# A change to a kernel

A Trainium2 kernel in raw Bass. Each change is traced through the code before it is run; then its result is given, and at the end why.

## The inputs

From the reference program:

~~~python
D_MODEL = 1024
BATCH = 1
SEQ = 256
DEPTH = 2
CHUNK = 64
Q_BLOCK = 128
HEAD_DIM = 64
EPS = 1e-6
NEG_INF = -1e30
A_HEADS = 8
A_KV_HEADS = 2
A_GROUP = A_HEADS // A_KV_HEADS
A_WINDOW = 128
A_WIN_CHUNKS = A_WINDOW // CHUNK
B_HEADS = 8
IDX_HEADS = 8
IDX_DIM = 32
TOPK_MAX = 256
C_HEADS = 8
C_Q_LORA = 384
C_KV_LORA = 256
C_NOPE = 64
C_ROPE = 32
C_V = 64
ROPE_BASE = 10000.0
NUM_BUCKETS = 32
MAX_DISTANCE = 128
N_BRANCH = 3
BRANCH_W = A_HEADS * HEAD_DIM
XA_HEADS = 4
XA_HEAD_DIM = D_MODEL // XA_HEADS
N_MEM = 256
D_FF = 3584
N_EXPERTS = 8
TOP_K_EXPERTS = 2
IN_SPLITS = (A_HEADS * HEAD_DIM, A_KV_HEADS * HEAD_DIM, A_KV_HEADS * HEAD_DIM,
             B_HEADS * HEAD_DIM, HEAD_DIM, HEAD_DIM,
             IDX_HEADS * IDX_DIM, IDX_DIM, IDX_HEADS,
             C_Q_LORA, C_KV_LORA, C_ROPE,
             N_BRANCH * D_MODEL)
IN_COLS = sum(IN_SPLITS)
kernel_name = "chunk_causal_hybrid_gated_mixers_moe"
~~~

The reference program's inputs, by name, type and shape:

~~~text
x: float32 [1, 256, 1024]
mem: float32 [1, 256, 1024]
rel_bias: float32 [32, 16]
norm_mix: float32 [2, 1024]
w_in: float32 [2, 1024, 5448]
sinks: float32 [2, 8]
mla_q_norm: float32 [2, 384]
mla_kv_norm: float32 [2, 256]
mla_w_uq: float32 [2, 384, 768]
mla_w_ukv: float32 [2, 256, 1024]
w_branch: float32 [2, 3, 512, 1024]
w_out: float32 [2, 1024, 1024]
norm_xa: float32 [2, 1024]
norm_mem: float32 [2, 1024]
xa_wq: float32 [2, 1024, 1024]
xa_wkv: float32 [2, 1024, 2048]
xa_wo: float32 [2, 1024, 1024]
norm_ffn: float32 [2, 1024]
ffn_w_gu: float32 [1, 1024, 7168]
ffn_w_down: float32 [1, 3584, 1024]
moe_w_router: float32 [1, 1024, 8]
moe_b_router: float32 [1, 8]
moe_w_gu: float32 [1, 8, 1024, 7168]
moe_w_down: float32 [1, 8, 3584, 1024]
final_norm: float32 [1024]
~~~

## The kernel

This version passes the check below. Parts that the changes do not touch are left out, as marked.

~~~python
from contextlib import ExitStack, contextmanager
import numpy as np
import concourse.bass as bass
from concourse import mybir
F32 = mybir.dt.float32
F32R = mybir.dt.float32r
I32 = mybir.dt.int32
ALU = mybir.AluOpType
ACT = mybir.ActivationFunctionType
AX = mybir.AxisListType
P = 128
S = 256
NT = S // P
D = 1024
KD = D // P
# ... lines 16 to 40 left out
C_IDENT, C_IOTA, C_TRI, C_ONES = 0, 128, 256, 384
C_COS, C_SIN, C_FLIP, N_CONST = 512, 544, 576, 704
# ... lines 43 to 63 left out
class Tally:
# ... lines 65 to 75 left out
    def mark(self, sem, *step, by=1):
        self.total[sem] += by
        self.last = (self.names[sem], self.total[sem], self.loop)
        if step:
            self.steps[step] = self.last
        return by
# ... lines 82 to 86 left out
    def at(self, *step):
        if self.known is None:
            return 1
        name, value, loop = self.known[0][step]
        if loop is None or loop != self.loop:
            return value
        return self.i * self.known[1][(loop, name)] + value
    @contextmanager
    def perhaps(self):
        after = dict(self.total)
        yield
        self.total = after
    def previous(self, *step):
        if self.known is None:
            return 1
        name, value, loop = self.known[0][step]
        per_trip = self.known[1][(loop, name)]
        return self.i * per_trip + (value - per_trip)
    def final(self, *step):
        if self.known is None:
            return 1
        name, value, loop = self.known[0][step]
        return value + (self.known[2][loop] - 1) * self.known[1][(loop, name)]
    @contextmanager
    def trips(self, eng, loop, n):
        before = dict(self.total)
# ... lines 113 to 117 left out
        for sem in self.total:
# ... lines 119 to 138 left out
def plan(w):
# ... lines 140 to 157 left out
    for l in range(DEPTH):
        w_in = w["w_in"][l]
        product(l, "PA", w_in, D, 0, 768)
        product(l, "PB", w_in, D, COL_B, 936)
        product(l, "PC", w_in, D, COL_C, 672, 336)
        product(l, "GA", w_in, D, COL_G, D)
        product(l, "UQ", w["mla_w_uq"][l], C_QL, 0, C_H * C_QK)
        product(l, "UKV", w["mla_w_ukv"][l], C_KVL, 0, C_H * (C_NOPE + C_V))
        product(l, "YA", w["w_branch"][l, 0], 512, 0, D)
        product(l, "GB", w_in, D, COL_G + D, D)
        product(l, "YB", w["w_branch"][l, 1], 512, 0, D)
        product(l, "GC", w_in, D, COL_G + 2 * D, D)
        product(l, "YC", w["w_branch"][l, 2], 512, 0, D)
        product(l, "WO", w["w_out"][l], D, 0, D)
        product(l, "XK", w["xa_wkv"][l], D, 0, D)
        product(l, "XQ", w["xa_wq"][l], D, 0, D)
        product(l, "XV", w["xa_wkv"][l], D, D, D)
        product(l, "XO", w["xa_wo"][l], D, 0, D)
# ... lines 176 to 179 left out
def mixer_stream(gu, down):
# ... lines 181 to 185 left out
    def down_units(col, width):
        for row in range(col, col + width, 256):
            out.append(("D", down, row, 2, 0, D))
# ... lines 189 to 195 left out
def trunk(nc, a, out, consts, onehot, known):
    with ExitStack() as ctx:
        tally = Tally(nc, ctx, known)
        mark, same, now, at, previous, final = tally.mark, tally.same, tally.now, tally.at, tally.previous, tally.final
# ... lines 200 to 202 left out
        def place(name, shape, dt=F32, offset=None):
            size = int(np.prod(shape[1:])) * 4
            if offset is None:
                offset = room[0]
                room[0] += (size + 31) // 32 * 32
            return nc.alloc_sbuf_tensor_at(name, shape, dt, offset=offset)
        whi = place("whi", [P, PIECE_SLOTS, PIECE], F32R)
        wlo = place("wlo", [P, PIECE_SLOTS, PIECE], F32R)
        hT_hi = place("hT_hi", [P, KD, S], F32R)
        hT_lo = place("hT_lo", [P, KD, S], F32R)
        region = room[0]
        room[0] += 72 * 1024 + 512
        x = place("x", [P, NT, D])
        h_at = room[0]
        h = place("h", [P, NT, D])
# ... lines 218 to 220 left out
        cst = place("cst", [P, N_CONST])
# ... lines 222 to 228 left out
        K1 = 1024
# ... lines 230 to 255 left out
        merged = place("merged", [P, NT, D], offset=region + 56 * K1 + 512)
        gate = place("gate", [P, NT, D], offset=region + 64 * K1 + 512)
        gain = [place(f"gain{i}", [P, D], offset=region + 64 * K1 + 512 + 4 * K1 * i) for i in range(2)]
        rope_tmp = place("rope_tmp", [P, 4, C_H * 16], offset=region + 28 * K1)
        bias_vec = place("bias_vec", [16, 384], offset=region + 4 * K1)
        y_out = place("y_out", [P, NT, D], offset=biasA_at)
        y_junk = place("y_junk", [P, NT, D], offset=biasA_at + 8 * K1)
# ... lines 263 to 265 left out
        hm = place("hm", [P, NT, D], offset=region)
        kX = place("kX", [P, NT, D], offset=region)
# ... lines 268 to 270 left out
        vX = place("vX", [P, NT, D], offset=region + 32 * K1)
        qXT = place("qXT", [P, KD, S], offset=region + 40 * K1)
        smX = place("smX", [P, NT, X_H, MEM], offset=region + 48 * K1)
        pTX = place("pTX", [P, NT, 2, X_H, P], offset=region + 56 * K1)
# ... lines 275 to 283 stand in the diff
        hidT_lo = place("hidT_lo", [P, 2, 4, P], F32R, offset=region + 23 * K1)
        hidw = place("hidw", [P, 2, WIDE], offset=region + 36 * K1)
        hidTw_hi = place("hidTw_hi", [P, 12, P], F32R, offset=region + 44 * K1)
# ... lines 287 to 292 stand in the diff
        r_lo = place("r_lo", [P, KD, E], F32R, offset=region + 29 * K1 + 512)
        r_bias = place("r_bias", [P, E], offset=region + 29 * K1 + 768)
        logits_T = place("logits_T", [E, S], offset=region + 35 * K1)
# ... lines 296 to 298 left out
        sem = tally.semaphore
        raw_loaded = [sem(f"raw{i}_loaded") for i in range(RAW_SLOTS)]
        gain_loaded = [sem(f"gain{i}_loaded") for i in range(2)]
        bank_full = [sem(f"bank{b}_full") for b in range(8)]
        act_freed = [sem(f"bank{b}_freed_by_act") for b in range(8)]
        dve_freed = [sem(f"bank{b}_freed_by_dve") for b in range(8)]
        freed = (act_freed, dve_freed)
# ... lines 306 to 310 left out
        expert_step = sem("expert_step")
# ... lines 312 to 326 left out
        piece_used = sem("piece_used")
# ... lines 328 to 335 left out
        rstd_ready = sem("rstd_ready")
        sinks_loaded = sem("sinks_loaded")
        squares_ready = sem("squares_ready")
# ... lines 339 to 344 stand in the diff
        y_normed = sem("y_normed")
        bias_dram = nc.dram_tensor("bias_by_difference", [16, 384], F32, kind="Internal")
        bank = [ctx.enter_context(nc.psum_tensor(f"bank{b}", [P, 512], F32)) for b in range(8)]
        ident = cst[:, C_IDENT:C_IDENT + P]
# ... lines 349 to 366 left out
        class Splitter:
            def __init__(self, eng, high):
                self.eng, self.high, self.next = eng, high, 0
            def one(self, p, unit, off, size):
                slot, ps = unit % RAW_SLOTS, p % PIECE_SLOTS
                src = raw[:, slot, off:off + size]
                if self.high:
                    if off == 0:
                        self.eng.wait_ge(raw_loaded[slot], at("raw", unit))
                    if p >= PIECE_SLOTS:
                        self.eng.wait_ge(piece_used, now(piece_used, p - PIECE_SLOTS + 1))
                    self.eng.activation(whi[:, ps, 0:size], src, ACT.Copy).then_inc(high_ready, mark(high_ready, "high", p))
                else:
                    self.eng.wait_ge(high_ready, now(high_ready, p + 1))
                    self.eng.tensor_tensor(wlo[:, ps, 0:size], src, whi[:, ps, 0:size].bitcast(F32),
                                           ALU.subtract).then_inc(low_ready, mark(low_ready, "low", p))
# ... lines 383 to 405 left out
        def summed(l, name, b, t):
            return bank_full[lin_bank(l, name, b, 0)] if t == 0 else piece_used
# ... lines 408 to 465 left out
        def fill(pe, b, reader):
            if tally.total[b, "act"]:
                pe.wait_ge(act_freed[b], now(act_freed[b], tally.total[b, "act"]))
            if tally.total[b, "dve"]:
                pe.wait_ge(dve_freed[b], now(dve_freed[b], tally.total[b, "dve"]))
            tally.total[b, reader] += 1
# ... lines 472 to 480 left out
        def dense_pe(pe, turn_rest, turn_next):
            def turn_hidden(g, ready):
                for t in range(NT):
                    pe.wait_ge(dve_freed[2 + t], ready[t])
                    fill(pe, t, "dve")
                    for i in range(4):
                        ins = pe.transpose(bank[t][:, i * P:(i + 1) * P], hid[:, t, i * P:(i + 1) * P], ident)
                    ins.then_inc(bank_full[t], mark(bank_full[t], g, "hid", t))
            def piece(p, jobs, half=None, hidden=None):
                pe.wait_ge(high_ready, at("high", p))
# ... lines 491 to 512 left out
                ins.then_inc(piece_used, mark(piece_used, "used", p))
# ... lines 514 to 517 left out
            def gate_up_first(g, p):
                for b0, reader in ((0, "act"), (2, "dve")):
                    for t in range(NT):
                        fill(pe, b0 + t, reader)
# ... lines 522 to 527 left out
            def gate_up(g, p, between):
                for b0, reader in ((0, "act"), (2, "dve")):
                    for t in range(NT):
                        fill(pe, b0 + t, reader)
# ... lines 532 to 549 left out
            pe.wait_ge(expert_step, at("dense", "zero"))
            for b in range(4, 8):
                fill(pe, b, "dve")
                pe.matmul(bank[b][:, :], hidT_hi[:, 0, 0], hT_hi[:, 0:2, :], start=True, stop=False)
            with tally.trips(pe, "dense", J - 1):
                gate_up("dense", P0 + 8, [previous("dense", "act", t) for t in range(NT)])
                down("dense", P0 + 16)
            turn_hidden("dense last", [final("dense", "act", t) for t in range(NT)])
            down_last("dense last", P0 + PIECES - 4)
        def dense_act(act, sp_):
# ... lines 560 to 562 left out
            def silu(g, free):
                act.wait_ge(piece_used, at(g, "G"))
                act.wait_ge(rstd_ready, at(0, "ffn", "rstd"))
                for t in range(NT):
                    if free:
                        act.wait_ge(dve_freed[2 + t], free[t])
                    act.activation(sil[:, t], bank[t][:, :], ACT.Silu, scale=rstd(0, "ffn", t)).then_inc(act_freed[t], mark(act_freed[t], g, "silu", t))
            def high_hidden(g):
                for t in range(NT):
                    act.wait_ge(bank_full[t], at(g, "hid", t))
                    act.activation(hidT_hi[:, t], heads(bank[t][:, :], 4), ACT.Copy).then_inc(
# ... lines 574 to 577 left out
            with tally.trips(act, "dense", J - 1):
                pieces(P0 + 8, 6)
                silu("dense", [previous("dense", "act", t) for t in range(NT)])
# ... lines 581 to 586 left out
        def dense_dve(dve, sp_):
# ... lines 588 to 590 left out
            def times_up(g):
                for t in range(NT):
                    dve.wait_ge(act_freed[t], at(g, "silu", t))
                    dve.wait_ge(piece_used, at(g, "U"))
                    dve.scalar_tensor_tensor(hid[:, t], bank[2 + t][:, :], rstd(0, "ffn", t), sil[:, t], ALU.mult, ALU.mult).then_inc(
                        dve_freed[2 + t], mark(dve_freed[2 + t], g, "act", t))
            def low_hidden(g):
                for t in range(NT):
                    dve.wait_ge(high_copied, at("hi", g, "hid", t))
                    dve.tensor_tensor(hidT_lo[:, t], heads(bank[t][:, :], 4), hidT_hi[:, t].bitcast(F32),
                                      ALU.subtract).then_inc(dve_freed[t], mark(dve_freed[t], "lo", g, "hid", t))
# ... lines 602 to 612 left out
        def dense_out(dve, c):
            dve.wait_ge(piece_used, at("dense", "out", c))
            cs = slice(512 * c, 512 * c + 512)
            for t in range(NT):
                b = 4 + 2 * t + c
                dve.tensor_tensor(x[:, t, cs], bank[b][:, :], x[:, t, cs], ALU.add).then_inc(
                    dve_freed[b], mark(dve_freed[b], "dense", "added", t, c))
            for t in range(NT):
                dve.wait_ge(dve_freed[4 + 2 * t + c], at("dense", "added", t, c))
        def gather_pe(pe, g, which):
            pe.wait_ge(expert_step, at(g, "pick", which))
            if which == "first":
                pe.wait_ge(norm_ready, at(1, "ffn", "normed", 1))
            for half in range(2):
                b = GATHER[half]
                fill(pe, b, "dve")
                for i in range(4):
                    for t in range(NT):
                        ins = pe.matmul(bank[b][:, i * P:(i + 1) * P], h[:, t, (4 * half + i) * P:(4 * half + i + 1) * P],
                                        pick[:, t], start=t == 0, stop=t == NT - 1)
                ins.then_inc(bank_full[b], mark(bank_full[b], g, "gather", which, half))
        def gathered_pe(pe, g, which):
# ... lines 635 to 646 stand in the diff
        def hid_parts(j):
            return [(6 + c, 512 * c, 8 * (j == len(BLOCKS) - 1) + 4 * c) for c in range(BLOCKS[j][1] // 512)]
# ... lines 649 to 658 stand in the diff
                q = [0]
                def piece(acts, parts, ends):
                    p = p0 + q[0]
                    q[0] += 1
                    pe.wait_ge(high_ready, at("high", p))
# ... lines 664 to 669 left out
                    for c, (k, b, first, last) in enumerate(parts):
                        wl = wlo[:, p % PIECE_SLOTS, 512 * c:512 * c + 512]
                        ins = pe.matmul(bank[b][:, :], hi[:, k], wl, start=False, stop=last)
                        if ends and last and c == 0:
                            ins.then_inc(bank_full[4], mark(bank_full[4], g, "out0"))
                    ins.then_inc(piece_used, mark(piece_used, "used", p))
                def columns(name, j, first=0, last=None):
                    b0 = 0 if name == "G" else 2
                    width = BLOCKS[j][1]
                    if first == 0:
                        for c in range(width // 512):
                            fill(pe, b0 + c, "act" if name == "G" else "dve")
# ... lines 682 to 686 left out
                            parts = [(per * i + c, b0, per * i + c == 0, per * i + c == KD - 1) for c in range(per)]
                        piece((xg_hi, xg_lo), parts, False)
                    same(g, name, j)
                def down(j, first=0, last=None):
# ... lines 691 to 697 stand in the diff
                            pe.wait_ge(dve_freed[parts[i // 4][0]], at("lo", g, "hid", j, i // 4))
                        k = parts[0][2] + i
                        ends = j == len(BLOCKS) - 1 and i == n - 1
                        piece((hidTw_hi, hidTw_lo), [(k, 4 + c, j == 0 and i == 0, ends) for c in range(2)], ends)
                def turn_hidden(j):
                    for c, (b, col, k) in enumerate(hid_parts(j)):
                        pe.wait_ge(dve_freed[2 + c], at(g, "act", j, c))
                        fill(pe, b, "dve")
                        for i in range(4):
                            ins = pe.transpose(bank[b][:, i * P:(i + 1) * P], hidw[:, j % 2, col + i * P:col + (i + 1) * P], ident)
                        ins.then_inc(bank_full[b], mark(bank_full[b], g, "hid", j, c))
                N = len(BLOCKS)
                for j in range(N):
                    columns("G", j)
                    if j:
                        turn_hidden(j - 1)
                        columns("U", j)
                    else:
# ... lines 716 to 722 stand in the diff
                        columns("U", j, first=4)
                    if j == N - 1:
                        gather_pe(pe, g, "next")
# ... lines 726 to 731 left out
                same(g, "out1")
                gathered_pe(pe, g, "next")
                pe.wait_ge(act_freed[5], at(g, "scatter_out"))
            for t in range(NT):
                back_pe(pe, g, "last", t)
        def mixer_act(act, sp_, g):
            l, u0, p0, trips, rnd = MIXERS[g]
            def high_gathered(which):
                for half in range(2):
# ... lines 741 to 750 stand in the diff
                    for _ in range(n):
                        sp_.one(p0 + q[0], u0 + q[0] // 2, PIECE * (q[0] % 2), PIECE)
                        q[0] += 1
                def high_hidden(j):
                    for c, (b, col, k) in enumerate(hid_parts(j)):
                        act.wait_ge(bank_full[b], at(g, "hid", j, c))
                        act.activation(hidTw_hi[:, k:k + 4], heads(bank[b][:, :], 4), ACT.Copy).then_inc(
                            high_copied, mark(high_copied, "hi", g, "hid", j, c))
                def silu(j):
                    act.wait_ge(piece_used, at(g, "G", j))
                    for c in range(BLOCKS[j][1] // 512):
# ... lines 762 to 769 stand in the diff
                act.wait_ge(bank_full[BACK[1][1]], at(g, "back", "previous", 1, 1))
                act.wait_ge(bank_full[5], at(g, "scatter"))
                act.activation(scatter[:, :, :], heads(bank[5][:, 0:2 * P], 2),
                               ACT.Copy).then_inc(act_freed[5], mark(act_freed[5], g, "scatter_out"))
# ... lines 774 to 781 left out
                silu(3)
                pieces(3)
                high_gathered("next")
# ... lines 785 to 823 stand in the diff
                    for _ in range(n):
                        sp_.one(p0 + q[0], u0 + q[0] // 2, PIECE * (q[0] % 2), PIECE)
                        q[0] += 1
                def low_hidden(j):
                    for c, (b, col, k) in enumerate(hid_parts(j)):
                        dve.wait_ge(high_copied, at("hi", g, "hid", j, c))
                        dve.tensor_tensor(hidTw_lo[:, k:k + 4], heads(bank[b][:, :], 4), hidTw_hi[:, k:k + 4].bitcast(F32),
                                          ALU.subtract).then_inc(dve_freed[b], mark(dve_freed[b], "lo", g, "hid", j, c))
                def act_times_up(j):
                    dve.wait_ge(piece_used, at(g, "U", j))
                    for c in range(BLOCKS[j][1] // 512):
                        cs = slice(512 * c, 512 * c + 512)
                        dve.wait_ge(act_freed[c], at(g, "silu", j, c))
# ... lines 837 to 844 stand in the diff
                add_back("previous", 1)
                pieces(4)
                act_times_up(0)
                dve.wait_ge(bank_full[5], at(g, "scatter"))
# ... lines 849 to 861 left out
                pieces(2)
                act_times_up(3)
                low_gathered("next")
# ... lines 865 to 872 stand in the diff
            dve.wait_ge(bank_full[7], at("logits_turned"))
            dve.wait_ge(router_loaded, at("r_b"))
            for t in range(NT):
                dve.scalar_tensor_tensor(rt[:, 0, t], bank[7][:, t * E:(t + 1) * E], rstd(1, "ffn", t), r_bias[:, :],
                                         ALU.mult, ALU.add).then_inc(*((dve_freed[7], mark(dve_freed[7], "logits")) if t else
# ... lines 878 to 882 left out
            dve.tensor_scalar(rs[:, 4:6].unsqueeze(2), rt[:, 8, :, 0:1], -1.0, None, ALU.mult).then_inc(
                top_ready, mark(top_ready, "top"))
            for t in range(NT):
# ... lines 886 to 888 left out
                dve.tensor_scalar(rt[:, 2, t], rt[:, 0, t], second, None, ALU.is_equal).then_inc(vector_step, mark(vector_step))
                dve.wait_ge(vector_step, tally.total[vector_step])
            dve.tensor_reduce(rs[:, 0:2], rt[:, 1], AX.X, ALU.add).then_inc(vector_step, mark(vector_step))
            dve.wait_ge(vector_step, tally.total[vector_step])
            dve.tensor_scalar(rs[:, 2:4], rs[:, 0:2], -1.0, 2.0, ALU.mult, ALU.add).then_inc(vector_step, mark(vector_step))
# ... lines 894 to 899 left out
            for sh in (1, 2, 4):
                dve.tensor_copy(rt[:, b_, :, 0:sh], rt[:, a_, :, 0:sh]).then_inc(vector_step, mark(vector_step))
                dve.wait_ge(vector_step, tally.total[vector_step])
                dve.tensor_tensor(rt[:, b_, :, sh:E], rt[:, a_, :, sh:E], rt[:, a_, :, 0:E - sh], ALU.add).then_inc(
# ... lines 904 to 910 left out
            dve.tensor_tensor(rt[:, 5], rt[:, b_], rt[:, 2], ALU.mult).then_inc(vector_step, mark(vector_step))
            dve.wait_ge(vector_step, tally.total[vector_step])
            dve.tensor_tensor(rt[:, 5], rt[:, 5], rt[:, 1], ALU.add).then_inc(choice_ready, mark(choice_ready, "chosen"))
            dve.wait_ge(choice_ready, at("chosen"))
            dve.wait_ge(exp_ready, at("rexp", 1))
            dve.tensor_tensor(rt[:, 7], rt[:, 6], rt[:, 5], ALU.mult).then_inc(vector_step, mark(vector_step))
            dve.wait_ge(vector_step, tally.total[vector_step])
            dve.tensor_reduce(rs[:, 6:8], rt[:, 7], AX.X, ALU.add).then_inc(vector_step, mark(vector_step))
# ... lines 919 to 921 left out
            for t in range(NT):
                dve.tensor_scalar(rt[:, 7, t], rt[:, 7, t], rs[:, 8 + t:9 + t], None, ALU.mult).then_inc(
                    vector_step, mark(vector_step))
                dve.wait_ge(vector_step, tally.total[vector_step])
            dve.tensor_scalar(rt[:, 9], rt[:, 5], -4096.0, 4096.0, ALU.mult, ALU.add).then_inc(vector_step, mark(vector_step))
# ... lines 927 to 930 left out
            dve.tensor_tensor(rt[:, 10], bank[6][:, 0:16].rearrange("p (t e) -> p t e", t=NT), rt[:, 9], ALU.add).then_inc(
# ... lines 932 to 935 left out
            for rnd in range(2):
                dve.tensor_scalar(tab[:, rnd, 0:E, 0:2].rearrange("p e t -> p t e"), rt[:, 10], -float(P * rnd), None, ALU.add).then_inc(
# ... lines 938 to 945 left out
        def _(sp):
            x_in = a["x"].rearrange("b (t p) d -> p (b t) d", p=P)
            sp.dma_start(ident, consts[:, C_IDENT:C_IDENT + P]).then_inc(ident_loaded, mark(ident_loaded, "ident", by=16))
# ... lines 949 to 954 left out
            def straight(l):
                nonlocal n
                while units[n] is not None:
# ... lines 958 to 961 left out
                    if n == 1:
                        sp.dma_start(cst[:, C_IDENT + P:], consts[:, C_IDENT + P:]).then_inc(
# ... lines 964 to 1008 left out
        def _(pool):
# ... lines 1010 to 1024 left out
            for j in range(4):
                pool.wait_ge(act_freed[4 + j], at("biasA", j))
# ... lines 1027 to 1032 left out
            def normalise(l, m, t, n_heads, v):
                pool.wait_ge(exp_ready, at(l, m, "exp", t, n_heads - 1))
                pool.wait_ge(inverse_ready, at(l, m, "inverse", t))
                pool.tensor_tensor(v, v, sstats[:, MIX[m], t, 3, 0:n_heads].unsqueeze(2).to_broadcast([P, n_heads, v.shape[2]]),
                                   ALU.mult).then_inc(probs_ready, mark(probs_ready, l, m, "P", t))
                pool.wait_ge(probs_ready, at(l, m, "P", t))
            def rope(l):
                pool.wait_ge(consts_loaded, at("consts"))
                cos = cst[:, C_COS:C_COS + 32].rearrange("p (t r) -> p t r", t=NT)
                sin = cst[:, C_SIN:C_SIN + 32].rearrange("p (t r) -> p t r", t=NT)
                def turn(x1, x2, c, s_, tmp, key):
                    for n, (o, x_, y_) in enumerate(((tmp[0], x1, c), (tmp[1], x2, s_), (tmp[2], x1, s_), (tmp[3], x2, c))):
                        pool.tensor_tensor(o, x_, y_, ALU.mult).then_inc(rope_step, mark(rope_step, l, key, n))
                        pool.wait_ge(rope_step, at(l, key, n))
                    pool.tensor_tensor(x1, tmp[0], tmp[1], ALU.subtract).then_inc(rope_step, mark(rope_step, l, key, 4))
                    pool.wait_ge(rope_step, at(l, key, 4))
                    pool.tensor_tensor(x2, tmp[2], tmp[3], ALU.add).then_inc(rope_step, mark(rope_step, l, key, "done"))
# ... lines 1050 to 1115 left out
        def _(act):
# ... lines 1117 to 1120 left out
            def half_square(l, q, t):
                cs = slice(512 * q, 512 * q + 512)
                act.activation(merged[:, t, cs], x[:, t, cs], ACT.Square, accum_out=half_sq(l, q, t)).then_inc(
# ... lines 1124 to 1130 left out
            def transposed_high(key, hi, kt0, t, b, kts=4):
                act.wait_ge(bank_full[b], at(*key))
                act.activation(hi[:, kt0:kt0 + kts, t * P:(t + 1) * P], heads(bank[b][:, 0:kts * P], kts), ACT.Copy).then_inc(
# ... lines 1134 to 1138 left out
            def evac(l, name, b, t, parts, func=ACT.Copy):
                bk = lin_bank(l, name, b, t)
                act.wait_ge(summed(l, name, b, t), at("lin", l, name, b, t))
                for i, (dst, src, sc) in enumerate(parts(bank[bk])):
                    ins = act.activation(dst, src, func, scale=rstd(l, "mix", t) if name in FROM_X else sc)
                    if i == len(parts(bank[bk])) - 1:
                        ins.then_inc(act_freed[bk], mark(act_freed[bk], "evac", l, name, b, t))
# ... lines 1146 to 1156 left out
            def normalise(l, m, t, buf):
                st = sstats[:, MIX[m], t]
                act.wait_ge(inverse_ready, at(l, m, "inverse", t))
                for hh in range(4, 8):
                    act.activation(buf[:, hh, 0:NK[t]], buf[:, hh, 0:NK[t]], ACT.Copy, scale=st[:, 3, hh:hh + 1]).then_inc(
                        probs_by_act, mark(probs_by_act, l, m, "P by act", t))
            def take_out(l, key, jobs):
                for i, (b, dst, src) in enumerate(jobs):
                    if i % 2 == 0:
                        act.wait_ge(bank_full[b], at(l, key, i))
                        act.activation(dst, src, ACT.Copy).then_inc(act_freed[b], mark(act_freed[b], l, key, i, "out"))
# ... lines 1168 to 1171 left out
            def weighed_high(l, m, t):
                act.wait_ge(bank_full[PV_BANK[t]], at(l, m, "pv", t))
                if t == 0 and m != "A":
                    act.wait_ge(piece_used, at("lin", l, "YA" if m == "B" else "YB", 1, 1))
                act.activation(oT_hi[:, :, t * P:(t + 1) * P], heads(bank[PV_BANK[t]][:, :], 4), ACT.Copy).then_inc(
                    high_copied, mark(high_copied, l, m, "oT_hi", t))
            def gates(l, name, b):
                for t in range(NT):
                    evac(l, name, b, t, lambda bb: [(gate[:, t, 512 * b:512 * b + 512], bb[:, 0:512], 1.0)], ACT.Sigmoid)
# ... lines 1181 to 1188 left out
            act.activation(bias_vec[:, :], bank[4][0:16, 0:384], ACT.Copy).then_inc(
                act_freed[4], mark(act_freed[4], "bias_vec_out"))
            act.wait_ge(act_freed[4], at("bias_vec_out"))
            act.dma_start(bias_dram.ap(), bias_vec[:, :]).then_inc(bias_stored, mark(bias_stored, "bias_stored", by=16))
            for l in range(DEPTH):
# ... lines 1194 to 1204 left out
                else:
                    for t in range(NT):
                        for c in range(2):
                            act.wait_ge(dve_freed[4 + 2 * t + c], at("dense", "added", t, c))
# ... lines 1209 to 1213 left out
                if l == 0:
                    for j in range(4):
                        act.wait_ge(bank_full[4 + j], at("bias", j))
                        act.activation(biasA[:, 2 * j:2 * j + 2, :], heads(bank[4 + j][:, :], 2),
                                       ACT.Copy).then_inc(act_freed[4 + j], mark(act_freed[4 + j], "biasA", j))
# ... lines 1219 to 1338 left out
                if l:
                    act.wait_ge(router_loaded, at("r_b"))
                    act.activation(r_hi[:, :, :], r_raw[:, :, :], ACT.Copy).then_inc(high_copied, mark(high_copied, "r_hi"))
# ... lines 1342 to 1356 left out
                act.wait_ge(piece_used, at("used", blocks[(l, "XO", 1)].piece0 + 1))
                to_high(l, "T3", hT_hi, (0,))
                act.wait_ge(piece_used, at("lin", l, "XO", 1, 1))
# ... lines 1360 to 1363 left out
                if l:
                    act.wait_ge(bank_full[0], at("router"))
                    act.activation(logits_T[:, :], bank[0][0:E, 0:S], ACT.Copy).then_inc(
# ... lines 1367 to 1376 left out
            def final_squares(g):
                for t in range(NT):
                    act.wait_ge(dve_freed[BACK[t][0]], at(g, "added", "last", t, 0))
                    act.wait_ge(dve_freed[BACK[t][1]], at(g, "added", "last", t, 1))
# ... lines 1381 to 1388 left out
        def _(pe):
            def linear(l, name, b, hi, lo, *turned, first=0, last=None):
# ... lines 1391 to 1397 left out
                for n_, (u, off, k0, kp) in list(enumerate(blk.pieces))[first:last]:
                    p = blk.piece0 + n_
                    pe.wait_ge(high_ready, at("high", p))
# ... lines 1401 to 1422 left out
                    ins.then_inc(piece_used, mark(piece_used, "used", p))
# ... lines 1424 to 1481 left out
            pe.wait_ge(ident_loaded, at("ident"))
            for l in range(DEPTH):
# ... lines 1484 to 1685 left out
                if l:
# ... lines 1687 to 1703 left out
                    pe.wait_ge(act_freed[0], at("logits_out"))
# ... lines 1705 to 1727 left out
        def _(dve):
            sp_ = Splitter(dve, False)
            def norm_ms(l, name):
# ... lines 1731 to 1734 left out
                if name == "lora":
                    v = stats[:, c0:c0 + 4].rearrange("p (t q) -> p q t", q=2)
                    o = stats[:, c0 + 4:c0 + 8].rearrange("p (t q) -> p q t", q=2)
                    dve.tensor_scalar(o[:, 0], v[:, 0], 1.0 / C_QL, EPS, ALU.mult, ALU.add).then_inc(vector_step, mark(vector_step))
                    dve.wait_ge(vector_step, tally.total[vector_step])
                    dve.tensor_scalar(o[:, 1], v[:, 1], 1.0 / C_KVL, EPS, ALU.mult, ALU.add).then_inc(
                        mean_ready, mark(mean_ready, *key, "ms"))
                else:
                    dve.tensor_scalar(stats[:, c0 + n:c0 + 2 * n], stats[:, c0:c0 + n], 1.0 / D, EPS, ALU.mult, ALU.add).then_inc(
                        mean_ready, mark(mean_ready, *key, "ms"))
            def norm(l, name, src, dst, g):
# ... lines 1746 to 1750 left out
                for t in range(NT):
                    dve.scalar_tensor_tensor(dst[:, t, :], src[:, t, :], stats[:, c0 + 2 * n + t:c0 + 2 * n + t + 1], gain[g][:, :],
                                                        ALU.mult, ALU.mult).then_inc(norm_ready, mark(norm_ready, *key, "h", t))
            def times_gain(l, name, q, t):
                cs = slice(512 * q, 512 * q + 512)
                if name == "XO":
                    dve.wait_ge(dve_freed[lin_bank(l, "XO", q, t)], at("merge", l, "XO", q, t))
                dve.tensor_tensor(h[:, t, cs], x[:, t, cs], gain[0][:, cs], ALU.mult).then_inc(
                    norm_ready, mark(norm_ready, l, "ffn" if name == "XO" else name, "h", q, t))
            def transposed_low(key, hi, lo, kt0, t, b, kts=4):
                dve.wait_ge(high_copied, at("hi", *key))
                ts = slice(t * P, (t + 1) * P)
                dve.tensor_tensor(lo[:, kt0:kt0 + kts, ts], heads(bank[b][:, 0:kts * P], kts),
                                             hi[:, kt0:kt0 + kts, ts].bitcast(F32), ALU.subtract).then_inc(
# ... lines 1765 to 1796 left out
            def masked_max(l, m, t, n_heads, nk, buf, sink=False):
# ... lines 1798 to 1801 left out
                else:
# ... lines 1803 to 1807 left out
                    dve.tensor_tensor(st[:, 2], sinks[:, l, 0], st[:, 0], ALU.add).then_inc(
                        max_ready, mark(max_ready, l, m, "nmax", t))
            def inverse(l, m, t, n_heads, sink=False):
                st = sstats[:, MIX[m], t]
                dve.wait_ge(exp_ready, at(l, m, "exp", t, n_heads - 1))
                if sink:
                    dve.wait_ge(exp_ready, at(l, m, "esink", t))
                    dve.tensor_tensor(st[:, 1], st[:, 1], st[:, 2], ALU.add).then_inc(vector_step, mark(vector_step))
# ... lines 1816 to 1818 left out
            def normalise(l, m, t, buf):
# ... lines 1820 to 1822 left out
                dve.tensor_tensor(v, v, sstats[:, MIX[m], t, 3, 0:4].unsqueeze(2).to_broadcast([P, 4, NK[t]]), ALU.mult).then_inc(
                    probs_by_dve, mark(probs_by_dve, l, m, "P by dve", t))
            def add_mask(l, t):
                v = smB[t][:, :, 0:NK[t]]
                dve.wait_ge(mask_ready, at(l, "topk", t))
                dve.tensor_tensor(v, v, score[:, t, 0:NK[t]].unsqueeze(1).to_broadcast([P, 8, NK[t]]), ALU.add).then_inc(
# ... lines 1829 to 1842 left out
            def weighed_low(l, m, t):
# ... lines 1844 to 1846 left out
                dve.tensor_tensor(oT_lo[:, :, ts], heads(bank[b][:, :], 4), oT_hi[:, :, ts].bitcast(F32), ALU.subtract).then_inc(
                    dve_freed[b], mark(dve_freed[b], l, m, "oT", t))
            def merge(l, name, b, t, first):
                bk = lin_bank(l, name, b, t)
                dve.wait_ge(summed(l, name, b, t), at("lin", l, name, b, t))
                dve.wait_ge(act_freed[lin_bank(l, "G" + name[1], b, t)], at("evac", l, "G" + name[1], b, t))
                cs = slice(512 * b, 512 * b + 512)
                if first:
                    dve.tensor_tensor(merged[:, t, cs], bank[bk][:, 0:512], gate[:, t, cs], ALU.mult).then_inc(
                        dve_freed[bk], mark(dve_freed[bk], "merge", l, name, b, t))
                else:
                    dve.tensor_tensor(gate[:, t, cs], bank[bk][:, 0:512], gate[:, t, cs], ALU.mult).then_inc(
                        dve_freed[bk], mark(dve_freed[bk], "gated", l, name, b, t))
                    dve.wait_ge(dve_freed[bk], at("gated", l, name, b, t))
                    dve.tensor_tensor(merged[:, t, cs], merged[:, t, cs], gate[:, t, cs], ALU.add).then_inc(
                        merged_ready, mark(merged_ready, "merge", l, name, b, t))
            def add_to_x(l, name, b, t):
                bk = lin_bank(l, name, b, t)
                dve.wait_ge(summed(l, name, b, t), at("lin", l, name, b, t))
                cs = slice(512 * b, 512 * b + 512)
                dve.tensor_tensor(x[:, t, cs], bank[bk][:, 0:512], x[:, t, cs], ALU.add).then_inc(
# ... lines 1868 to 1889 left out
            def topk(l, t, first, last):
# ... lines 1891 to 1896 left out
                if last == TOPK // 8:
                    dve.tensor_scalar(sc, sc, 0.5 * TAKEN, NEG, ALU.is_gt, ALU.mult).then_inc(
                        mask_ready, mark(mask_ready, l, "topk", t))
            for l in range(DEPTH):
# ... lines 1901 to 1929 left out
                if l == 0:
                    dve.wait_ge(sinks_loaded, at("sinks"))
                    dve.tensor_scalar(sinks[:, :, 1, :], sinks[:, :, 0, :], -1.0, None, ALU.mult).then_inc(vector_step, mark(vector_step))
# ... lines 1933 to 1963 left out
                for t in range(NT):
                    for q, (o, w_) in enumerate(((0, C_QL), (C_QL, C_KVL))):
                        v = tokC[:, t, o:o + w_]
                        dve.scalar_tensor_tensor(v, v, stats[:, c0 + 8 + 2 * t + q:c0 + 9 + 2 * t + q], lora_gain[:, o:o + w_],
                                                            ALU.mult, ALU.mult).then_inc(
# ... lines 1969 to 2078 left out
                for t in range(NT):
                    for half in range(2):
                        b = 4 + 2 * t + half
                        dve.wait_ge(bank_full[b], at(l, "X", "S", t, b))
                        dve.tensor_scalar(smX[:, t, 2 * half:2 * half + 2, :], heads(bank[b][:, :], 2), X_D ** -0.5, None,
                                                     ALU.mult).then_inc(dve_freed[b], mark(dve_freed[b], l, "X", "scaled", t, b))
# ... lines 2085 to 2098 left out
                if l:
                    dve.wait_ge(high_copied, at("r_hi"))
                    dve.tensor_tensor(r_lo[:, :, :], r_raw[:, :, :], r_hi[:, :, :].bitcast(F32), ALU.subtract).then_inc(
# ... lines 2102 to 2111 left out
                if not l:
                    sp_.dense(P0, 2)
                    dve.memset(hidT_hi[:, 0, 0].bitcast(F32), 0.0).then_inc(expert_step, mark(expert_step, "dense", "zero"))
# ... lines 2115 to 2124 left out
                dve.tensor_tensor(stats[:, c0:c0 + 2], stats[:, c:c + 2], stats[:, c + 2:c + 4], ALU.add).then_inc(
# ... lines 2126 to 2186 left out
~~~

## The check

Each version is built for the chip and then run in the instruction-level simulator with its race detector on. The run must end, and the outputs must be finite and agree with the reference within bounds. A version can fail by a data race, a semaphore race, a deadlock, NaN or inf, wrong values, a read of memory that it has not written, or a refusal by the build. The simulator fills memory that was never written with NaN and refuses most reads of bytes that still belong to an earlier tile.

## Change 1, to the kernel above

~~~diff
--- before.py
+++ after.py
@@ -275,9 +275,9 @@
         xg_hi = place("xg_hi", [P, KD, P], F32R, offset=region)
         xg_lo = place("xg_lo", [P, KD, P], F32R, offset=region + 4 * K1)
         pick = place("pick", [P, NT, P], offset=region + 8 * K1)
-        pick_gated = place("pick_gated", [P, NT, P], offset=region + 9 * K1)
-        scatter = place("scatter", [P, NT, P], offset=region + 10 * K1)
-        y = place("y", [P, D], offset=region + 11 * K1)
+        scatter = place("scatter", [P, NT, P], F32R, offset=region + 10 * K1)
+        y_hi = place("y_hi", [P, D], F32R, offset=region + 11 * K1)
+        y_lo = place("y_lo", [P, D], F32R, offset=region + 56 * K1)
         hid = place("hid", [P, 2, 512], offset=region + 15 * K1)
         sil = place("sil", [P, NT, 512], offset=region + 31 * K1)
         hidT_hi = place("hidT_hi", [P, 2, 4, P], F32R, offset=region + 19 * K1)
@@ -287,6 +287,7 @@
         hidTw_lo = place("hidTw_lo", [P, 12, P], F32R, offset=region + 50 * K1)
         tab = place("tab", [P, 2, E + 1, 4], offset=region + 27 * K1)
         cur = place("cur", [P, 4], offset=region + 27 * K1 + 512)
+        gate_back = place("gate_back", [P, 2], offset=region + 27 * K1 + 576)
         rt = place("rt", [P, 12, NT, E], offset=region + 28 * K1)
         r_raw = place("r_raw", [P, KD, E], offset=region + 29 * K1)
         r_hi = place("r_hi", [P, KD, E], F32R, offset=region + 29 * K1 + 256)
@@ -339,6 +340,7 @@
         table_loaded = sem("table_loaded")
         top_ready = sem("top_ready")
         vector_step = sem("vector_step")
+        y_high = sem("y_high")
         x_loaded = [sem(f"x{q}_loaded") for q in range(2)]
         ident_loaded = sem("ident_loaded")
         first_gain_loaded = sem("first_gain_loaded")
@@ -635,12 +637,13 @@
             for half in range(2):
                 pe.wait_ge(dve_freed[GATHER[half]], at("lo", g, "gather", which, half))
         def back_pe(pe, g, which, t):
-            pe.wait_ge(act_freed[4], at(g, "y0", which))
-            pe.wait_ge(dve_freed[5], at(g, "y1", which))
+            pe.wait_ge(dve_freed[4], at(g, "y", 0, which))
+            pe.wait_ge(dve_freed[5], at(g, "y", 1, which))
             for nb in range(2):
                 b = BACK[t][nb]
                 fill(pe, b, "dve")
-                pe.matmul(bank[b][:, :], scatter[:, t], y[:, 512 * nb:512 * nb + 512], start=True,
+                pe.matmul(bank[b][:, :], scatter[:, t], y_hi[:, 512 * nb:512 * nb + 512], start=True, stop=False)
+                pe.matmul(bank[b][:, :], scatter[:, t], y_lo[:, 512 * nb:512 * nb + 512], start=False,
                           stop=True).then_inc(bank_full[b], mark(bank_full[b], g, "back", which, t, nb))
         GATHER = (1, 3)
         BACK = ((6, 7), (6, 7))
@@ -649,10 +652,10 @@
         def mixer_pe(pe, g):
             l, u0, p0, trips, rnd = MIXERS[g]
             gather_pe(pe, g, "first")
-            fill(pe, 4, "act")
+            fill(pe, 4, "dve")
             fill(pe, 5, "dve")
             for nb in range(2):
-                pe.matmul(bank[4 + nb][:, :], scatter[:, 0], cst[:, 0:512], start=True,
+                pe.matmul(bank[4 + nb][:, :], scatter[:, 0], hT_hi[:, 0:2, :], start=True,
                           stop=True).then_inc(bank_full[4 + nb], mark(bank_full[4 + nb], g, "empty", nb))
             gathered_pe(pe, g, "first")
             with tally.trips(pe, g, trips):
@@ -691,7 +694,7 @@
                     parts = hid_parts(j)
                     n = 4 * len(parts)
                     if j == 0 and first == 0:
-                        fill(pe, 4, "act")
+                        fill(pe, 4, "dve")
                         fill(pe, 5, "dve")
                     for i in list(range(n))[first:last]:
                         if i % 4 == 0:
@@ -716,7 +719,7 @@
                         back_pe(pe, g, "previous", 0)
                         fill(pe, 5, "act")
                         for t in range(NT):
-                            ins = pe.transpose(bank[5][:, t * P:(t + 1) * P], pick_gated[:, t], ident)
+                            ins = pe.transpose(bank[5][:, t * P:(t + 1) * P], pick[:, t], ident)
                         ins.then_inc(bank_full[5], mark(bank_full[5], g, "scatter"))
                         columns("U", j, last=4)
                         back_pe(pe, g, "previous", 1)
@@ -741,10 +744,14 @@
                     act.wait_ge(bank_full[GATHER[half]], at(g, "gather", which, half))
                     act.activation(xg_hi[:, 4 * half:4 * half + 4], heads(bank[GATHER[half]][:, :], 4),
                                    ACT.Copy).then_inc(high_copied, mark(high_copied, "hi", g, "gather", which, half))
-            def take_y0(which):
-                act.activation(y[:, 0:512], bank[4][:, :], ACT.Copy).then_inc(act_freed[4], mark(act_freed[4], g, "y0", which))
+            def take_y(which, full):
+                for nb in range(2):
+                    act.wait_ge(full[nb][0], full[nb][1])
+                    act.activation(y_hi[:, 512 * nb:512 * nb + 512], bank[4 + nb][:, :], ACT.Copy).then_inc(
+                        y_high, mark(y_high, g, "y", nb, which))
             high_gathered("first")
             act.wait_ge(bank_full[4], at(g, "empty", 0))
+            act.wait_ge(bank_full[5], at(g, "empty", 1))
             with tally.trips(act, g, trips):
                 q = [0]
                 def pieces(n):
@@ -762,8 +769,7 @@
                         act.activation(hidw[:, j % 2, 512 * c:512 * c + 512], bank[c][:, :],
                                        ACT.Silu).then_inc(act_freed[c], mark(act_freed[c], g, "silu", j, c))
                 pieces(3)
-                act.wait_ge(bank_full[4], previous(g, "out0"))
-                take_y0("previous")
+                take_y("previous", [(bank_full[4], previous(g, "out0")), (piece_used, previous(g, "out1"))])
                 pieces(9)
                 silu(0)
                 pieces(2)
@@ -785,39 +791,42 @@
                 pieces(2)
                 high_hidden(3)
                 pieces(7)
-            act.wait_ge(bank_full[4], final(g, "out0"))
-            take_y0("last")
+            take_y("last", [(bank_full[4], final(g, "out0")), (piece_used, final(g, "out1"))])
         def mixer_dve(dve, sp_, g):
             l, u0, p0, trips, rnd = MIXERS[g]
             def find(which, row):
+                dve.tensor_copy(gate_back[:, :], cur[:, 2:4]).then_inc(expert_step, mark(expert_step, g, "gate back", which))
+                dve.wait_ge(expert_step, at(g, "gate back", which))
                 dve.tensor_copy(cur[:, :].unsqueeze(1), row).then_inc(expert_step, mark(expert_step, g, "cur", which))
                 dve.wait_ge(expert_step, at(g, "cur", which))
                 iota = cst[:, C_IOTA:C_IOTA + P]
                 for t in range(NT):
                     dve.tensor_scalar(pick[:, t], iota, cur[:, t:t + 1], None, ALU.is_equal).then_inc(
-                        expert_step, mark(expert_step))
-                for t in range(NT):
-                    dve.tensor_scalar(pick_gated[:, t], iota, cur[:, t:t + 1], cur[:, 2 + t:3 + t], ALU.is_equal,
-                                      ALU.mult).then_inc(expert_step, mark(expert_step, g, "pick", which))
+                        expert_step, mark(expert_step, g, "pick", which))
             def low_gathered(which):
                 for half in range(2):
                     dve.wait_ge(high_copied, at("hi", g, "gather", which, half))
                     b = GATHER[half]
                     dve.tensor_tensor(xg_lo[:, 4 * half:4 * half + 4], heads(bank[b][:, :], 4), xg_hi[:, 4 * half:4 * half + 4].bitcast(F32),
                                       ALU.subtract).then_inc(dve_freed[b], mark(dve_freed[b], "lo", g, "gather", which, half))
-            def take_y1(which):
-                dve.tensor_copy(y[:, 512:1024], bank[5][:, :]).then_inc(dve_freed[5], mark(dve_freed[5], g, "y1", which))
+            def take_y(which):
+                for nb in range(2):
+                    dve.wait_ge(y_high, at(g, "y", nb, which))
+                    cs = slice(512 * nb, 512 * nb + 512)
+                    dve.tensor_tensor(y_lo[:, cs], bank[4 + nb][:, :], y_hi[:, cs].bitcast(F32), ALU.subtract).then_inc(
+                        dve_freed[4 + nb], mark(dve_freed[4 + nb], g, "y", nb, which))
             def add_back(which, t):
                 for nb in range(2):
                     b = BACK[t][nb]
                     dve.wait_ge(bank_full[b], at(g, "back", which, t, nb))
                     cs = slice(512 * nb, 512 * nb + 512)
-                    dve.tensor_tensor(x[:, t, cs], bank[b][:, :], x[:, t, cs],
-                                      ALU.add).then_inc(dve_freed[b], mark(dve_freed[b], g, "added", which, t, nb))
-            dve.memset(scatter[:, :, :], 0.0).then_inc(expert_step, mark(expert_step))
+                    dve.scalar_tensor_tensor(x[:, t, cs], bank[b][:, :], gate_back[:, t:t + 1], x[:, t, cs], ALU.mult,
+                                             ALU.add).then_inc(dve_freed[b], mark(dve_freed[b], g, "added", which, t, nb))
+            dve.memset(scatter[:, :, :].bitcast(F32), 0.0).then_inc(expert_step, mark(expert_step))
+            dve.memset(cur[:, :], 0.0).then_inc(expert_step, mark(expert_step, g, "no gate"))
+            dve.wait_ge(expert_step, at(g, "no gate"))
             find("first", tab[:, rnd, 0:1, :])
             low_gathered("first")
-            dve.wait_ge(bank_full[5], at(g, "empty", 1))
             with tally.trips(dve, g, trips) as e:
                 q = [0]
                 def pieces(n):
@@ -837,8 +846,7 @@
                         dve.tensor_tensor(hidw[:, j % 2, cs], hidw[:, j % 2, cs], bank[2 + c][:, :], ALU.mult).then_inc(
                             dve_freed[2 + c], mark(dve_freed[2 + c], g, "act", j, c))
                 pieces(3)
-                dve.wait_ge(piece_used, previous(g, "out1"))
-                take_y1("previous")
+                take_y("previous")
                 pieces(7)
                 add_back("previous", 0)
                 pieces(4)
@@ -865,8 +873,7 @@
                 pieces(4)
                 low_hidden(3)
                 pieces(6)
-            dve.wait_ge(piece_used, final(g, "out1"))
-            take_y1("last")
+            take_y("last")
             for t in range(NT):
                 add_back("last", t)
         def route(dve):
~~~

### Trace

1. Hunks, in order.
- Placement: `pick_gated` and `y` go. `scatter` becomes F32R. `y_hi` is at region+11K and `y_lo` at region+56K.
- `gate_back` [P,2] is at region+27K+576.
- New semaphore `y_high`.
- `back_pe`: the first wait moves from `act_freed[4]` to `dve_freed[4]`, the second stays on `dve_freed[5]` with a new key, and two matmuls per bank add hi and lo.
- `mixer_pe`: bank 4's reader becomes "dve", and the empty matmul's moving operand becomes `hT_hi[:, 0:2, :]`. The reader changes again in `down`.
- The transpose into bank 5 reads `pick`.
- ACT: `take_y0` becomes `take_y`, which fills both halves of `y_hi` and increments `y_high`. A wait on bank 5's "empty" is added.
- DVE: `find` saves the old gates, `pick_gated` is dropped, `take_y1` becomes `take_y` with a subtract, `add_back` multiplies by `gate_back`, and `cur` is zeroed first.

2. Space. `y_hi` takes 1024*4 = 4096 bytes, 11K to 15K, and `hid` starts at 15K. `y_lo` takes 56K to 60K. `hidTw_lo` is 12*128*4 = 6144 bytes from 50K, so it ends at 56K exactly. `gate_back` takes bytes 576 to 584 after 27K; `cur` ends at 528 and `rt` begins at 28K. `merged` and `pTX` share 56K to 60K, but they belong to the attention phases. No overlap is visible among the mixer's printed buffers.

3. Operands. `scatter`, `y_hi`, `y_lo` and `hT_hi` are all F32R, so each changed matmul has a matching pair. `hT_hi[:, 0:2, :]` is 2*256 = 512 columns, one bank. `scatter` is zeroed through `.bitcast(F32)`, the way the passing code zeroes `hidT_hi[:, 0, 0]`; zero is exact. The subtract and `add_back` each take one PSUM tensor and one SBUF tensor. The Trainium skill's PSUM page allows a VectorE instruction at most one PSUM tensor input, so both are legal.

4. Gates on trip 0. Could `cur` be copied unwritten? `dve.memset(cur[:, :], 0.0)` and the wait on "no gate" come before `find("first", ...)`, so `gate_back` gets zeros, and the empty product is zero as well. The multiply is finite as long as `hT_hi` is. For later trips the place of `find("next")` relative to `add_back("previous", 1)` lies in lines left out.

5. Bank 4 counts. Fills: one for empty and one per trip in `down(0)`. Frees on `dve_freed[4]`: one `take_y("previous")` per trip and one "last". With T trips that is T+1 of each. Bank 5's "dve" fills match in the same way. On ACT, `previous(g, "out0")` in trip 0 resolves to the "empty" increment of `bank_full[4]`. Bank 5's first product is covered by the new `act.wait_ge(bank_full[5], at(g, "empty", 1))`. The reader accounting balances.

6. New names in the tally. ACT executes `mark(y_high, g, "y", nb, which)`. DVE executes `mark(dve_freed[4 + nb], g, "y", nb, which)`. Are those separate records? `mark` does `self.steps[step] = self.last`, with `step` the tuple after the semaphore; the semaphore is not part of the key. Both calls write the key (g, "y", nb, which). Elsewhere in this kernel a tag keeps such pairs apart: "hi", g, "hid" against "lo", g, "hid" against g, "hid". Here there is none, so one record overwrites the other.

7. What the waits then read. `at` takes `name, value, loop = self.known[0][step]` and returns that value without comparing `name` to the semaphore waited on. The users are `dve.wait_ge(y_high, at(g, "y", nb, which))`, and on PE `pe.wait_ge(dve_freed[4], at(g, "y", 0, which))` and `pe.wait_ge(dve_freed[5], at(g, "y", 1, which))`. One group receives the other semaphore's number.

8. Which record survives. The engine bodies are printed in the order sp, pool, act, pe, dve. If they are traced in that order, DVE's mark is last, and the key holds a `dve_freed[4 + nb]` total. PE's waits are then right and DVE's wait on `y_high` is wrong.

9. Numbers. `dve_freed[4]` is cumulative. In the cross attention, DVE marks "scaled" on banks 4 to 7; bank 4 gets one per layer, so 2. `dense_out(0)` with t = 0 marks bank 4 again, so at least 3 before any mixer. The first mixer's `take_y("previous")` mark for nb = 0 is therefore at least 4. `y_high` is new, used only in `take_y`, and rises from 0; in trip 0 ACT raises it to 2 (nb = 0, 1). DVE waits for `y_high` >= 4 or more.

10. Can ACT reach 4 while DVE is stopped? Its next `take_y` is in trip 1 (or "last"), and waits for `bank_full[4]` at trip 0's "out0". PE issues that at the end of trip 0's down projection. Before it PE runs `back_pe(pe, g, "previous", 0)` in the j = 0 branch, which waits for `dve_freed[4]` to reach its trip 0 value, exactly the increment the stopped DVE `take_y` would give. ACT needs PE, PE needs DVE, DVE needs ACT's `y_high`. The cycle is closed, and it does not depend on timing.

11. The other tracing order. If ACT's mark were last, the key would hold `y_high` values 1 and 2 in trip 0. PE's waits on `dve_freed[4]` and `dve_freed[5]` would already be met by earlier increments, so after the loop `back_pe(pe, g, "last", t)` could read `y_lo` before `take_y("last")` writes it. That would be a race instead. The decorators are in lines left out, but the printed order puts DVE last.

12. Remaining places. The key (g, "pick", which) is now marked for t = 0 and t = 1; the last one wins and covers both picks, so `gather_pe` waits for both. `expert_step` keys "gate back", "cur" and "no gate" are distinct. `BACK` and the "back" keys keep one increment per bank, on the second matmul, and matmuls complete in program order by the TensorE page of the Trainium skill.

13. Weighing. Layout, operands, fills and gates show no fault in the printed lines. The shared key (g, "y", nb, which) is a certain fault; with DVE traced last it asks `y_high` for a count that it cannot reach in the first trip of the first mixer, and three engines stop. A race on `y_lo` is the lesser possibility, under the opposite order. The forecast is a deadlock.

Verdict before the run: it deadlocks (chance of passing: 4 in 100).

### Result

The version deadlocked.

~~~text
DeadlockException: Deadlock detected!
simulate(): machine quiescent with 13 timeline(s) still parked — deadlock:
  Core 0: ACT waits for PE, PE waits for DVE, DVE waits for ACT.
  The program has branches, so an instruction said to be still to come may never run.
  Core 0: ACT is stuck at I-2726 (Activation, kernel.py:380): piece_used (Sem153) is 289 and must be >= 290. PE I-9009 (Matmult, kernel.py:675) adds 1 on each pass of its loop, and PE is stuck in that loop at I-9038; 167 more instructions would add to it.
  Core 0: PE is stuck at I-9038 (Matmult, kernel.py:675): low_ready (Sem142) is 289 and must be >= 290. DVE I-12848 (TensorTensor, kernel.py:383) adds 1 on each pass of its loop, and DVE is stuck in that loop at I-12860; 167 more instructions would add to it.
  Core 0: DVE is stuck at I-12860 (TensorTensor,
~~~

## Trying a fix

Steps 6 to 10 found this: one key serves `y_high` and `dve_freed`. PE lacks `low_ready` 290 (289), and ACT lacks `piece_used` 290 (289). This closes before step 10's `back_pe`. DVE's line is cut, so its likely stop is `take_y`. A "hi" tag separates the records.

~~~diff
--- before.py
+++ after.py
@@ -749,5 +749,5 @@
                     act.wait_ge(full[nb][0], full[nb][1])
                     act.activation(y_hi[:, 512 * nb:512 * nb + 512], bank[4 + nb][:, :], ACT.Copy).then_inc(
-                        y_high, mark(y_high, g, "y", nb, which))
+                        y_high, mark(y_high, "hi", g, "y", nb, which))
             high_gathered("first")
             act.wait_ge(bank_full[4], at(g, "empty", 0))
@@ -812,5 +812,5 @@
             def take_y(which):
                 for nb in range(2):
-                    dve.wait_ge(y_high, at(g, "y", nb, which))
+                    dve.wait_ge(y_high, at("hi", g, "y", nb, which))
                     cs = slice(512 * nb, 512 * nb + 512)
                     dve.tensor_tensor(y_lo[:, cs], bank[4 + nb][:, :], y_hi[:, cs].bitcast(F32), ALU.subtract).then_inc(
~~~

DVE now reads `y_high`'s own count, which ACT reaches before its next pieces, while PE's waits keep the `dve_freed` record. Each `take_y` then frees banks 4 and 5 once per fill. No instruction, space or count is added. The remaining risk is a fault that the stop hid, such as the left-out place of `find("next")` or a left-out tile over `y_lo`; the printed order makes either unlikely. Chance of passing: 87 in 100.

The patched version passed the check.

The run confirms that the two-line rename cures the fault: the patched version passed, though it was not run on a chip. No wait is added, and no part of the change is given up. The forecast's remaining risks guessed at left-out lines, the place of `find("next")` and a tile over `y_lo`; the pass shows neither. The change's hunks were not tested one by one. The printed lines show no other place to mend.

## Why change 1 failed

The rule comes from the kernel's code: `mark` files its record under the step alone, and `at` never compares the stored name with the semaphore waited on. Before the change, (g, "y0", which) and (g, "y1", which) kept the two records apart. A chip would hang too (not run), since the wait itself asks for a count that never comes; the hang page of the Trainium skill lists unsatisfiable semaphore waits as a cause.

The trace in hindsight. The trace's forecast was right, and steps 6 to 9 decided it. Step 10's waits are in the code and its conclusion holds, but the engines did not park at `bank_full[4]` and `back_pe`: in the run PE stopped earlier, at a piece matmul, and ACT in the splitter. The message's line on DVE is cut after `TensorTensor`; that DVE stopped at `take_y`'s wait on `y_high` rests on the pass, since the patch alters only the key of that wait and of its mark. Step 7's "returns that value" is incomplete: inside the mark's own loop `at` returns `self.i` times the per-trip count plus the value. The lower bounds 3 and 4, the `y_high` of 2, the byte sums and the T+1 counts recompute correctly. Step 2 is off in one bound: `merged` is placed at region+56K+512, so it shares `y_lo`'s range only from there, while `pTX` shares it from 56K.

Step 8 rested on left-out decorators; the deadlock supports its order. Step 11's race is conditional on the other order and was not run; the patched version has separate keys, so it cannot arise there.

To carry over. When a change adds or renames a mark, compare its step key with those of the other marks, leaving the semaphore out: if the table is keyed by the step alone, a later mark on another semaphore under the same key overwrites the record, and a wait can take the wrong semaphore's count.
